# A change to a kernel

A Trainium2 kernel in raw Bass. Each change is traced through the code before it is run; then its result is given, and at the end why.

## The inputs

From the reference program:

~~~python
D_MODEL = 1024
BATCH = 1
SEQ = 256
DEPTH = 2
HEAD_DIM = 64
ROPE_THETA = 10000.0
RET_HEADS = 4
RET_DK = 64
RET_DV = 64
RET_CHUNK = 128
SWA_Q_HEADS = 6
SWA_KV_HEADS = 2
SWA_WINDOW = 128
SWA_BLOCK = 128
MLA_HEADS = 6
MLA_Q_RANK = 384
MLA_KV_RANK = 256
MLA_NOPE = 64
MLA_ROPE = 32
MLA_V = 64
MLA_BLOCK = 128
RET_W = RET_HEADS * RET_DV
SWA_W = SWA_Q_HEADS * HEAD_DIM
MLA_W = MLA_HEADS * MLA_V
D_MIX = RET_W + SWA_W + MLA_W
IN_SIZES = (
    RET_HEADS * RET_DK,
    RET_HEADS * RET_DK,
    RET_W,
    RET_W,
    SWA_Q_HEADS * HEAD_DIM,
    SWA_KV_HEADS * HEAD_DIM,
    SWA_KV_HEADS * HEAD_DIM,
    MLA_Q_RANK,
    MLA_KV_RANK,
    MLA_ROPE,
)
IN_COLS = sum(IN_SIZES)
N_EXPERTS = 16
N_GROUPS = 4
EXPERTS_PER_GROUP = N_EXPERTS // N_GROUPS
TOP_K = 2
D_EXPERT = 256
DEEPNORM_ALPHA = (2 * DEPTH) ** 0.25
DEEPNORM_BETA = (8 * DEPTH) ** -0.25
LN_EPS = 1e-5
RMS_EPS = 1e-6
NEG_INF = -1e30
N_HEADS = 8
N_KV_HEADS = 2
GQA_GROUP = N_HEADS // N_KV_HEADS
def setup_inputs(seed=0):
    out = dict(first_inputs(seed))
    for name, value in second_inputs(seed + 1).items():
        if name != "x":
            out[name + "_2"] = value
    return out
def setup_inputs(seed=0):
    import zlib
    import numpy as np
    out = dict(_drawn_inputs(seed))
    spreads = {}
    factors = {'ret_gn_w': 8.0,
     'swa_sinks': 8.0,
     'mla_q_norm_w': 5.607,
     'mla_kv_norm_w': 5.541,
     'b_gate_2': 8.0,
     'attn_sink_2': 23.925}
    for name, (base, spread) in spreads.items():
        noise = np.random.default_rng([zlib.crc32(name.encode()), seed]).standard_normal(out[name].shape)
        drawn = base * np.exp(spread * noise) if base else spread * noise
        out[name] = __import__('jax').numpy.asarray(drawn.astype(out[name].dtype))
    for name, factor in factors.items():
        out[name] = (out[name] * factor).astype(out[name].dtype)
    return out
~~~

## The kernel

This version passes the check below. Parts that the changes do not touch are left out, as marked.

~~~python
import numpy as np
import concourse.bass as bass
from concourse import mybir
from contextlib import ExitStack
F32 = mybir.dt.float32
F32R = mybir.dt.float32r
I32 = mybir.dt.int32
ACT = mybir.ActivationFunctionType
ALU = mybir.AluOpType
AX = mybir.AxisListType
P = 128
T = 256
NC = T // P
D = 1024
DK = D // P
DEPTH = 2
# ... lines 17 to 27 left out
NE, FE = 16, 256
# ... lines 29 to 34 left out
RING = 3
# ... lines 36 to 38 left out
S1_UQ, S1_UKV, S1_RQ, S1_OUT = 6, 8, 10, 14
S1 = S1_OUT + 4
# ... lines 41 to 63 left out
def _constants():
# ... lines 65 to 99 left out
    for w in POOLS:
        lo, hi = np.clip(t - w // 2, 0, T), np.clip(t + w // 2, 0, T)
# ... lines 102 to 117 left out
def job_table(jobs):
    at, count, release = {}, {}, []
    for n, (name, signal) in enumerate(jobs):
        at.setdefault(name, n)
        count[signal] = count.get(signal, 0) + 1
        release.append((signal, count[signal]))
    return at, release
AT1, RELEASE1 = job_table(JOBS1)
# ... lines 126 to 131 stand in the diff
    def after(self, l, n):
        return l * self.per_layer + (n + self.first)
def program(nc, a, out):
    ctx = ExitStack()
    with ctx:
        def sb(name, shape, dt=F32):
            return ctx.enter_context(nc.sbuf_tensor("sb_" + name, shape, dt))
        def signal(name, per_layer=0, first=0):
            return Signal(ctx.enter_context(nc.semaphore(name)), per_layer, first)
# ... lines 141 to 147 left out
        lat_hi = sb("lat_hi", [P, 5, T], F32R)
        lat_lo = sb("lat_lo", [P, 5, T], F32R)
        act_hi, act_lo = lat_hi[:, 0:2, :], lat_lo[:, 0:2, :]
        last_hi, last_lo = lat_hi[:, 2:4, :], lat_lo[:, 2:4, :]
        zero = sb("zero", [1, 512], F32R)
# ... lines 153 to 160 stand in the diff
        sinks2 = sb("sinks2", [P, DEPTH, AH])
        nsink = sb("nsink", [P, 2 * AH])
        rbias = sb("rbias", [P, 16])
        poolw = sb("poolw", [P, 4, P])
        half = sb("half", [P, 16])
        rw = sb("rw", [P, DK * NE + 16])
# ... lines 167 to 171 left out
        with ExitStack() as turn:
            proj = turn.enter_context(nc.sbuf_tensor("sb_proj", [P, NC, IN2], F32))
            arena = turn.enter_context(nc.sbuf_tensor("sb_arena", [P, 11584], F32))
        unit_work = sb("unit_work", [P, 2 * NC * FE])
# ... lines 176 to 182 stand in the diff
        pair_y = [tuple((y[:, p % 2, :] if p < PAIRS - 2 else late[p % 2]) for y, late in ((y_hi, xs_out[0]), (y_lo, xs_out[1])))
                  for p in range(PAIRS)]
        xg = sb("xg", [P, 2, DK, 8 * CAP])
        of_slot = [lat_hi[:, p, :] if p < 5 else lat_lo[:, p - 5, :] for p in range(PAIRS)]
        xg_flat = xg[:, :, :, :].rearrange("p h k n -> p (h k n)")
        moe = [None] * MOE_RING + [xg[:, 1, 4 * i:4 * i + 4, :].rearrange("p k n -> p (k n)") for i in range(MOE_FIRST)]
        for slots, own in ((RAW_SLOT, slabs[0:3]), (WHI_SLOT, slabs[3:6]), (WLO_SLOT, slabs[6:9])):
# ... lines 190 to 195 stand in the diff
        ident = c("ident")
        def carve(start):
# ... lines 198 to 222 left out
        normed = proj[:, :, GB:GB + D]
        by_k = lambda t: t.rearrange("p (k q) -> p k q", k=DK)
# ... lines 225 to 250 left out
        lrstd = take(2)
        scores = take(32).rearrange("p (c e) -> p c e", c=NC)
        biased = take(32).rearrange("p (c e) -> p c e", c=NC)
        order = take(32).rearrange("p (g n) -> p g n", g=8)
        gscore, ghot = take(8), take(8)
        hot = take(32).rearrange("p (c e) -> p c e", c=NC)
# ... lines 257 to 262 left out
        bank = [ctx.enter_context(nc.psum_tensor(f"bank{i}", [P, 512], F32)) for i in range(8)]
        TPB = 4
# ... lines 265 to 267 left out
        def ybank(ch, n):
            return bank[2 * ch + n]
# ... lines 270 to 273 left out
        x_in = [signal(f"x_in{ch}") for ch in range(NC)]
        ident_in, block_in, block2_in = signal("ident_in"), signal("block_in"), signal("block2_in")
        cols_in, small_in, zero_set, set_up = signal("cols_in"), signal("small_in"), signal("zero_set"), signal("set_up")
# ... lines 277 to 282 stand in the diff
        moe_in = [signal(f"moe_in{i}", 16 * moe_uses(i)) for i in range(MOE_RING + MOE_FIRST)]
        F = {}
        for name, n, first in (
            ("x_ready", 4, 2), ("cols", 1, 0), ("cur", 1, 0), ("opT", 8, 0), ("op_hi", 4, 0), ("op_lo", 4, 0),
            ("blk_c0", 5, 0), ("proj", 10, 0), ("ss_raw", 4, 0), ("ssq", 1, 0), ("rstd", 1, 0), ("latT", 3, 0),
            ("lat_hi", 3, 0), ("lat_lo", 3, 0), ("mla_q", 4, 0), ("mla_kv", 8, 0),
            ("sk2", 1, 0), ("mla_rot", 1, 0), ("ret_rot", 1, 0),
            ("job", len(JOBS1), 0), ("copied", 23, 0), ("masked", 12, 0), ("weighted", 4, 0),
# ... lines 291 to 297 stand in the diff
            ("done_a", MOE // 2, MOE // 2), ("done_b", MOE // 2, MOE // 2), ("y0_a", PAIRS, 0), ("y0_b", PAIRS, 0),
            ("y_hi", 2 * PAIRS, 0), ("y_lo", 2 * PAIRS, 0), ("y", 4, 0), ("turned", 4, 0), ("xT2", 4, 0),
        ):
            F[name] = signal("f_" + name, n, first)
# ... lines 302 to 315 left out
        def slab_number(base, per_layer, l, j):
            return l * per_layer + (j + base)
        def halves(buffers, first, second):
            return [[t[:, o:o + n] for t in buffers] for o, n in ((0, first), (HALF, second))]
        def split_hi(act, raw_count, number, slot, first=HALF, second=HALF, parts=(0, 1)):
            for i, (r, h) in enumerate(halves((raw[slot], whi[slot]), first, second)):
                if i not in parts:
                    continue
                if i == 0:
                    act.wait_ge(slab_done.sem, number + 1)
# ... lines 326 to 337 left out
        def moe_done(engine, l, s, layers_ago=0):
            done = F["done_b" if s % 2 else "done_a"]
# ... lines 340 to 351 left out
        def _(sp):
# ... lines 353 to 400 left out
                    sp.dma_start(table[:, i, :], a[name][bass.ds(l, 1), :].to_broadcast([P, D])).then_inc(F["table"].sem, 16)
# ... lines 402 to 430 left out
                expert_slab(MOE_FIRST + XT_SLOT, lambda: sp.wait_ge(F["logit"].sem, F["logit"].after(l, 8)))
                for i, name in enumerate(("ln2_g", "ln2_b")):
                    sp.wait_ge(F["ln1"].sem, F["ln1"].after(l, 4))
                    sp.dma_start(table[:, i, :], a[name][bass.ds(l, 1), :].to_broadcast([P, D])).then_inc(F["table"].sem, 16)
# ... lines 435 to 460 left out
            for l in range(DEPTH):
# ... lines 462 to 480 left out
                if l == DEPTH - 1:
                    sp.wait_ge(G["gate_in"].sem, G["gate_in"].after(l, 8))
                    sp.dma_start(table[:, 0, :], a["final_norm_2"].rearrange("(o n) -> o n", o=1).to_broadcast([P, D])).then_inc(block2_in.sem, 16)
                ffn(l, S2_FFN2, a["ffn2_w1_2"], a["ffn2_w3_2"], a["ffn2_w2_2"])
            for ch in range(NC):
                for nh, done in enumerate((final_a, final_d) if ch == 0 else (final_d, final_a)):
                    sp.wait_ge(done.sem, ch + 1)
                    cols_of = slice(512 * nh, 512 * nh + 512)
                    sp.dma_start(out[0, ch * P:ch * P + P, cols_of], normed[:, ch, cols_of]).then_inc(stored.sem, 16)
            sp.wait_ge(stored.sem, 64)
        @block.gpsimd
        def _(pool):
            nc.gpsimd.memset(half[:], -0.5)
            nc.gpsimd.memset(zero[:].bitcast(F32), 0.0).then_inc(zero_set.sem, 1)
            pool.sem_inc(lo_made.sem, 2 * RING)
            pool.sem_inc(slab_done.sem, RING)
            pool.sem_inc(F["done_a"].sem, MOE // 2)
            pool.sem_inc(F["done_b"].sem, MOE // 2)
            nc.gpsimd.memset(rw[:, DK * NE:], 0.0)
            small_loads = (
# ... lines 501 to 503 left out
                (rbias[:], a["router_bias"].rearrange("(o n) -> o n", o=1).to_broadcast([P, 16])),
                (rw[:, 0:DK * NE].rearrange("p (k n) -> p k n", k=DK), a["router_w"].rearrange("(k p) n -> p k n", p=P)),
            )
            for ch in range(NC):
# ... lines 508 to 514 stand in the diff
                pool.dma_start(dst, src).then_inc(small_in.sem, 16)
            pool.wait_ge(small_in.sem, 16 * len(small_loads))
            pool.sem_inc(set_up.sem, 1)
            pool.wait_ge(lo_made.sem, 2 * S1_UQ + 2 * RING)
            pool.dma_start(per_block[:], a["constants"][:, COMMON:COMMON + PER_BLOCK]).then_inc(block_in.sem, 16)
            def rotate(x1, x2, cos, sin, t1, t2):
                tt = nc.gpsimd.tensor_tensor
                tt(t1, x1, sin, ALU.mult)
                tt(t2, x2, sin, ALU.mult)
                pool.drain()
                tt(x1, x1, cos, ALU.mult)
                tt(x2, x2, cos, ALU.mult)
                pool.drain()
                tt(x1, x1, t2, ALU.subtract)
                tt(x2, x2, t1, ALU.add)
                pool.drain()
            def heads(view, h, d, tab, n):
                return view.rearrange("p (h d) -> p h d", d=d)
            for l in range(DEPTH):
                pool.wait_ge(F["ssq"].sem, F["ssq"].after(l, 1))
                nc.gpsimd.tensor_tensor(mla_rstd, ssq, half[:, 0:4], ALU.pow).then_inc(F["rstd"].sem, 1)
                pool.wait_ge(F["proj"].sem, F["proj"].after(l, 6))
# ... lines 537 to 540 left out
                pool.drain()
                pool.sem_inc(F["sk2"].sem, 1)
                pool.wait_ge(F["mla_q"].sem, F["mla_q"].after(l, 4))
                pool.wait_ge(F["mla_kv"].sem, F["mla_kv"].after(l, 8))
# ... lines 545 to 554 left out
                pool.drain()
                pool.sem_inc(F["mla_rot"].sem, 1)
                pool.wait_ge(F["proj"].sem, F["proj"].after(l, 8))
# ... lines 558 to 563 left out
                pool.sem_inc(F["ret_rot"].sem, 1)
                pool.wait_ge(F["ret_var"].sem, F["ret_var"].after(l, 1))
                nc.gpsimd.tensor_tensor(gn[:, 16:24], gn[:, 8:16], half[:, 0:8], ALU.pow).then_inc(F["ret_rstd"].sem, 1)
# ... lines 567 to 572 stand in the diff
            for ch in range(NC):
                pool.wait_ge(F["x_ready"].sem, F["x_ready"].after(DEPTH, 2 * ch - 2))
                pool.sem_inc(G["x_ready"].sem, 1)
            def rms(l, stage):
                pool.wait_ge(G["ss"].sem, G["ss"].after(l, stage + 1))
# ... lines 578 to 580 left out
            pool.wait_ge(G["ss"].sem, G["ss"].after(0, 1))
            nc.gpsimd.tensor_tensor(rms2[:, 1:2], ss2[:, 1:2], half[:, 0:1], ALU.pow).then_inc(G["rstd"].sem, 1)
            for l in range(DEPTH):
# ... lines 584 to 586 left out
                pool.wait_ge(G["proj"].sem, G["proj"].after(l, 4))
# ... lines 588 to 596 left out
                pool.drain()
                pool.sem_inc(G["rot"].sem, 1)
# ... lines 599 to 603 left out
        def _(pe):
            pe.wait_ge(zero_set.sem, 1)
            pe.wait_ge(ident_in.sem, 16)
            def wait(S, name, l, n):
                pe.wait_ge(S[name].sem, S[name].after(l, n))
# ... lines 609 to 641 left out
                    i.then_inc(S["opT"].sem, 1)
            def kept_busy(times, n, src, b=TPB):
                for _ in range(times):
                    nc.tensor.matmul(bank[b][:, 0:n], ident, src, start=True, stop=True)
# ... lines 646 to 689 left out
            def open_residual(ch, halves_of=range(2)):
                for nh in halves_of:
                    nc.tensor.matmul(ybank(ch, nh)[:, :], c("alpha"), x[:, ch, 512 * nh:512 * nh + 512], start=True, stop=False)
# ... lines 693 to 712 left out
            class Jobs:
# ... lines 714 to 721 left out
                def done(self, i):
# ... lines 723 to 732 left out
            for l in range(DEPTH):
# ... lines 734 to 756 left out
                if l == 0:
                    kept_busy(5, P, ident)
                x_transposed(0)
                if l == 0:
                    block1(0, 0, x_ready((0, 2), (0, 2)), first_half=True)
# ... lines 762 to 769 stand in the diff
                    o = CQ + t * P
                    for ch in range(NC):
                        i = nc.tensor.transpose(bank[4 + t // 2][:, (t % 2) * T + ch * P:(t % 2) * T + ch * P + P], proj[:, ch, o:o + P], ident)
# ... lines 773 to 778 left out
                for h in range(2):
# ... lines 780 to 789 left out
                    i.then_inc(slab_done.sem, 1)
# ... lines 791 to 887 left out
                for tiles, ready in (((2, 3), 2), ((0, 1), 5)):
                    wait(F, "mix_lo", l, ready)
                    for ch in range(NC):
                        for t in tiles:
                            tok = slice(ch * P, ch * P + P)
# ... lines 893 to 933 stand in the diff
                def count(out, last):
                    nc.tensor.matmul(out, ones, hot[:, 0, :], start=True, stop=False)
                    return nc.tensor.matmul(out, last, hot[:, 1, :], start=False, stop=True)
                nc.tensor.matmul(b[:, 0:NE], before, hot[:, 0, :], start=True, stop=True)
                count(b[:, NE:2 * NE], before).then_inc(F["ranked"].sem, 1)
                count(bank[5][:, 0:NE], ones).then_inc(F["counted"].sem, 1)
                kept_busy(1, 512, const[:, 0:512], 7)
                wait(F, "sized", l, 1)
                size = pe.value_load(overflow[0:1, 0:1], min_val=0, max_val=T)
                def gather(half, k, b, ch):
                    to = in_slot[:, ch, 8 * half:8 * half + 8, :].rearrange("p e n -> p (e n)")
                    nc.tensor.matmul(b[:, :], xs_hi[:, ch, k, :], to, start=ch == 0, stop=False)
                    return nc.tensor.matmul(b[:, :], xs_lo[:, ch, k, :], to, start=False, stop=ch == 1)
                def early_gather():
                    wait(F, "xs_lo", l, 2)
                    wait(F, "in_slot", l, 1)
                    for k in range(4):
                        gather(0, k, gather_bank(k), 0)
                    wait(F, "xs_lo", l, 3)
                    wait(F, "in_slot", l, 2)
                    for k in range(4):
                        gather(0, k, gather_bank(k), 1).then_inc(F["gathered"].sem, 1)
                    wait(F, "xs_lo", l, 4)
                    for k, (name, n) in zip(range(4, DK), (("xg_a", 1), ("xg_d", 1), ("xg_a", 2), ("xg_a", 3))):
                        wait(F, name, l, n)
                        gather(0, k, gather_bank(k), 0)
                        gather(0, k, gather_bank(k), 1).then_inc(F["gathered"].sem, 1)
                def expert_slabs(s):
                    for n in (s, s + 1):
                        slot, use = moe_place(n)
                        pe.wait_ge(moe_in[slot].sem, moe_in[slot].after(l, 16 * (use + 1)))
                    return [moe[moe_place(n)[0]] for n in (s, s + 1)]
                streams = (slice(0, CAP), slice(CAP, P))
                done = ("done_a", "done_b")
                def pair_up(p):
# ... lines 969 to 972 left out
                    for h in range(2):
                        w = expert_slabs(up_slab(p, h))
                        for k in range(4):
# ... lines 976 to 979 left out
                            for e, r in enumerate(streams):
# ... lines 981 to 983 left out
                                if k == 3:
                                    i.then_inc(F[done[e]].sem, 1)
# ... lines 986 to 1026 left out
                def scatter(p, ch, nh):
                    wait(F, "y_lo", l, 2 * p + nh + 1)
                    hi, lo = (y[:, 512 * nh:512 * nh + 512] for y in pair_y[p])
# ... lines 1030 to 1118 left out
            for l in range(DEPTH):
# ... lines 1120 to 1136 left out
                        i.then_inc(G["opT"].sem, 1)
# ... lines 1138 to 1232 left out
                        i.then_inc(G["opT"].sem, 1)
# ... lines 1234 to 1250 left out
                for i in range(4):
                    h, nh = i // 2, i % 2
                    hi, lo = ((lat_hi, lat_lo), (op_hi, op_lo))[h]
# ... lines 1254 to 1265 left out
        def _(act):
            def wait(S, name, l, n):
                act.wait_ge(S[name].sem, S[name].after(l, n))
# ... lines 1269 to 1273 left out
            def units_hi(S, l, base, per_layer, j0, count, n0, col, more=True, second=lambda: None):
# ... lines 1275 to 1279 left out
                def silu(u, last_slab, chunks=range(NC)):
                    for ch in chunks:
# ... lines 1282 to 1285 left out
                        nc.scalar.activation(sg[:, ch, :], bank[HB + ch][:, 0:FE], ACT.Silu,
                                             scale=1.0 if col is None else col(ch)).then_inc(S["sg"].sem, 1)
# ... lines 1288 to 1313 left out
            for l in range(DEPTH):
# ... lines 1315 to 1381 left out
                for h in range(2):
                    act.wait_ge(slab_done.sem, slab_number(0, S1, l, S1_UQ + h) + 1 + RING)
                    for ch in range(NC):
                        nc.scalar.activation(proj[:, ch, MQ + 288 * h:MQ + 288 * h + 288], bank[2 + 4 * h + ch][:, 0:288], ACT.Copy,
                                             scale=mla_rstd[:, ch:ch + 1]).then_inc(F["mla_q"].sem, 1)
# ... lines 1387 to 1404 left out
                for n, h in enumerate(MLA_ORDER):
                    wait(F, "job", l, AT1["T_mla"] + n + 1)
                    nc.scalar.activation(mla_t[0:MD, h:h + MH + 1:MH, :], bank[4 + (AT1["T_mla"] + n) % 4][0:MD, :].rearrange("p (n t) -> p n t", n=2),
                                         ACT.Copy).then_inc(F["copied"].sem, 1)
# ... lines 1409 to 1416 left out
                act.drain()
# ... lines 1418 to 1424 left out
                def routing_out(n):
                    wait(F, "opT", l, 4 + n + 1)
                    ch, h = n // 2, n % 2
                    nc.scalar.activation(xT[:, 4 * h:4 * h + 4, ch * P:ch * P + P], bank[4 + n][:, :].rearrange("p (k t) -> p k t", k=4),
                                         ACT.Copy).then_inc(F["xT_a"].sem, 1)
                def logit_out(ch):
                    wait(F, "logit", l, 4 * ch + 4)
# ... lines 1432 to 1446 stand in the diff
                    wait(F, "gathered", l, k + 1)
                    nc.scalar.activation(xg[:, 0, k, :], gather_bank(k)[:, :], ACT.Copy).then_inc(F["xg_a"].sem, 1)
# ... lines 1449 to 1455 left out
                def down_hi(p, nh):
# ... lines 1457 to 1462 left out
                    nc.scalar.activation(pair_y[p][0][:, 512 * nh:512 * nh + 512], bank[6 + nh][:, :], ACT.Copy).then_inc(F["y_hi"].sem, 1)
                with act.If(size > CAP):
                    for n in range(4):
                        wait(F, "turned", l, n + 1)
                        ch, h = n // 2, n % 2
                        nc.scalar.activation(xT2[:, 4 * h:4 * h + 4, ch * P:ch * P + P], bank[4 + n][:, :].rearrange("p (k t) -> p k t", k=4),
                                             ACT.Copy).then_inc(F["xT2"].sem, 1)
# ... lines 1470 to 1480 left out
                    act.sem_inc(F["xT2"].sem, 4)
# ... lines 1482 to 1496 left out
            for l in range(DEPTH):
# ... lines 1498 to 1503 left out
                def operand_hi_k(stage, banks=TPB):
                    for n in range(4):
                        wait(G, "opT", l, (0, 4, 12)[stage] + n + 1)
                        for k in range(2):
                            t = 2 * n + k
                            i = nc.scalar.activation(op_hi[:, t, :], bank[banks + n][:, k * T:k * T + T], ACT.Copy,
                                                     scale=cur2[:, 8 * stage + t:8 * stage + t + 1])
# ... lines 1511 to 1629 left out
        def _(dve):
            tt, ts, stt = nc.vector.tensor_tensor, nc.vector.tensor_scalar, nc.vector.scalar_tensor_tensor
            def wait(S, name, l, n):
                dve.wait_ge(S[name].sem, S[name].after(l, n))
# ... lines 1634 to 1637 left out
            def slab_is_done(number):
                dve.wait_ge(slab_done.sem, number + 1 + RING)
# ... lines 1640 to 1673 left out
            def scaled_lo(ch, halves_of=range(2)):
                for h in halves_of:
                    dve.wait_ge(part_hi.sem, 2 * ch + h + 1)
                    for k in range(4):
                        if k == 2:
                            dve.wait_ge(G["op_hi"].sem, G["op_hi"].after(0, 2 * ch + h + 1))
# ... lines 1680 to 1693 left out
            for l in range(DEPTH):
                if l == 0:
                    for h, (made, lo) in enumerate(((first_hi, first_lo), (hi_made, lo_made))):
                        dve.wait_ge(made.sem, 1)
                        tile_of = slice(512 * h, 512 * h + 512)
                        tt(wlo[0][:, tile_of], raw[0][:, tile_of], whi[0][:, tile_of].bitcast(F32), ALU.subtract).then_inc(lo.sem, 1)
                        operand_lo_c(F, l, h, TPB, ((0, h),))
                    lo1(0, 0, (1,))
                operand_lo_c(F, l, 2, TPB, ((1, 0), (1, 1)))
                for j in range(1 if l == 0 else 2, 6):
                    if j < RING:
# ... lines 1705 to 1711 stand in the diff
                    layer_columns(0, VECTORS2, cur2, 7 * DEPTH).then_inc(G["cur"].sem, 1)
                dve.wait_ge(set_up.sem, 1)
# ... lines 1714 to 1719 stand in the diff
                ts(ssq[:, 0:2], ss_raw1[:, 0:2], 1.0 / 384, RMS_EPS, ALU.mult, ALU.add)
                ts(ssq[:, 2:4], ss_raw1[:, 2:4], 1.0 / 256, RMS_EPS, ALU.mult, ALU.add).then_inc(F["ssq"].sem, 1)
                for n, tiles in enumerate(((0, 1), (2, 3), (4,))):
# ... lines 1723 to 1729 left out
                def mask(group, n, seg, scale, name):
                    wait(F, "job", l, n + 1)
                    m = c(name).unsqueeze(1).to_broadcast([P, 3, P])
                    stt(out=s1[:, group % 2, :, seg * P:seg * P + P], in0=bank[4 + n % 4][:, 0:384].rearrange("p (h n) -> p h n", h=3),
                        scalar=scale, in1=m, op0=ALU.mult, op1=ALU.add).then_inc(F["masked"].sem, 1)
                def maxima(group):
                    b = group % 2
                    dve.drain()
                    o = 8 * b
                    row_max(negm[:, o:o + 3], s1[:, b, :, 0:P])
                    nc.vector.tensor_reduce(negm[:, o + 3:o + 6], s1[:, b, :, P:3 * P], axis=AX.X, op=ALU.max, negate=True) \
                        if group < 2 else \
                        nc.vector.tensor_reduce(negm[:, o + 3:o + 6], s1[:, b, :, P:3 * P], axis=AX.X, op=ALU.max, negate=True).then_inc(F["negm"].sem, 1)
                    if group < 2:
                        dve.drain()
# ... lines 1745 to 1791 left out
                for h in range(RH):
                    n = AT1["s_ret"] + h
                    wait(F, "job", l, n + 1)
                    tt(ret_w[:, h, :], bank[4 + n % 4][:, 0:384], decay[:, h, :], ALU.mult).then_inc(F["weighted"].sem, 1)
# ... lines 1796 to 1803 left out
                dve.drain()
                ts(gn[:, 0:8], gn[:, 0:8], 1.0 / HD, None, ALU.mult)
                dve.drain()
                tt(heads(rot1), o, by_head(0), ALU.subtract).then_inc(F["ret_out"].sem, 1)
                dve.drain()
                tt(rot2, rot1, rot1, ALU.mult)
                dve.drain()
                nc.vector.tensor_reduce(gn[:, 8:16], heads(rot2), axis=AX.X, op=ALU.add)
                dve.drain()
                ts(gn[:, 8:16], gn[:, 8:16], 1.0 / HD, LN_EPS, ALU.mult, ALU.add).then_inc(F["ret_var"].sem, 1)
                wait(F, "silu_g", l, 1)
                tt(ret_c, ret_c, proj[:, :, RG:RG + 256], ALU.mult)
                dve.drain()
                wait(F, "ret_rstd", l, 1)
                tt(heads(rot1), heads(rot1), by_head(16), ALU.mult).then_inc(F["ro"].sem, 1)
                mix_lo(2, AT1["o_mla"], 5, 2)
                mix_lo(3, AT1["o_mla"] + 1, 7, 1)
                mix_lo(4, AT1["T_ro"], 0, 2, True)
# ... lines 1822 to 1828 stand in the diff
                            there(ch, nh)
                            nc.vector.bn_stats(stats[:, ch, 6 * nh:6 * nh + 6], ybank(ch, nh)[:, :])
                            if ch and between is not None:
                                between(nh)
                        dve.drain()
                        nc.vector.bn_aggr(mv[:, ch, :], stats[:, ch, :])
                        dve.drain()
                        ts(lve[:, ch:ch + 1], mv[:, ch, 1:2], LN_EPS, None, ALU.add).then_inc(F["ln_var"].sem, 1)
                        for nh in range(2):
                            cols_of = slice(512 * nh, 512 * nh + 512)
                            stt(out=x[:, ch, cols_of], in0=ybank(ch, nh)[:, :], scalar=mv[:, ch, 0:1], in1=table[:, 0, cols_of],
# ... lines 1840 to 1864 stand in the diff
                def ranks(v, groups, diff, beats, out):
                    n = [P, groups, 4, 4]
                    least = c("beat4").rearrange("p (i j) -> p i j", i=4).unsqueeze(1).to_broadcast(n)
                    step(tt(diff, v.unsqueeze(2).to_broadcast(n), v.unsqueeze(3).to_broadcast(n), ALU.subtract))
# ... lines 1869 to 1875 left out
                step(nc.vector.tensor_reduce(gscore, off_diagonal, axis=AX.XY, op=ALU.max))
                by_chunk = lambda t: t.rearrange("p (c g) -> p c g", c=NC)
                ranks(by_chunk(gscore), NC, above[:, 0:NC, :, :], beats[:, 0:NC, :, :], order[:, 0:NC, :])
                step(ts(by_chunk(ghot), order[:, 0:NC, :], 1.0, None, ALU.is_lt))
                ranks(grouped, 8, above, beats, order)
                stt(out=hot.rearrange("p c (g n) -> p (c g) n", g=4), in0=order, scalar=2.0, in1=ghot.unsqueeze(2).to_broadcast([P, 8, 4]),
                    op0=ALU.is_lt, op1=ALU.mult).then_inc(F["hot"].sem, 1)
                wait(F, "ranked", l, 1)
                stt(out=slot_of, in0=bank[4][:, 0:2 * NE].rearrange("p (c e) -> p c e", c=NC), scalar=1.0, in1=hot, op0=ALU.add, op1=ALU.mult)
                wait(F, "counted", l, 1)
                nc.vector.tensor_reduce(overflow[:], bank[5][:, 0:NE], axis=AX.X, op=ALU.max).then_inc(F["sized"].sem, 1)
                dve.drain()
                def slots(half, ch):
                    n = [P, 8, CAP]
                    tt(in_slot[:, ch, 8 * half:8 * half + 8, :], c("slot").unsqueeze(1).to_broadcast(n),
                       slot_of[:, ch, 8 * half:8 * half + 8].unsqueeze(2).to_broadcast(n), ALU.is_equal).then_inc(F["in_slot"].sem, 1)
# ... lines 1892 to 1904 left out
                dve.drain()
# ... lines 1906 to 1910 left out
                dve.drain()
# ... lines 1912 to 1918 left out
                def down_lo(p, nh):
                    wait(F, "y_hi", l, 2 * p + nh + 1)
                    hi, lo = (y[:, 512 * nh:512 * nh + 512] for y in pair_y[p])
# ... lines 1922 to 2146 left out
            def scaled(ch, nh):
                cols_of = slice(512 * nh, 512 * nh + 512)
                tt(normed[:, ch, cols_of], x[:, ch, cols_of], table[:, 0, cols_of], ALU.mult).then_inc(final_scaled.sem, 1)
# ... lines 2150 to 2188 left out
~~~

## The check

Each version is built for the chip and then run in the instruction-level simulator with its race detector on. The run must end, and the outputs must be finite and agree with the reference within bounds. A version can fail by a data race, a semaphore race, a deadlock, NaN or inf, wrong values, a read of memory that it has not written, or a refusal by the build. The simulator fills memory that was never written with NaN and refuses most reads of bytes that still belong to an earlier tile. The race detector takes semaphore waits and drains, with what follows from them, as order. Queue order serves between TensorE's matmuls and transposes, except in the row-tile case below; on another engine it does not order a compute instruction's write after an earlier compute instruction's read, whatever the distance. It also counts as data races, when nothing orders them, two engines on one PSUM bank and 32-partition quadrant, reads included; two matmuls from different row tiles of one tiling mode into one bank and quadrant; and two Pool instructions in which different Q7 cores both read or both write the same 16 partitions, the cores being counted from each operand's start partition. A wait on an engine's compute instruction covers its earlier compute instructions. Most reads of SBUF or PSUM bytes last written under another tensor's name are refused, padding included.

## Change 1, to the kernel above

~~~diff
--- before.py
+++ after.py
@@ -126,6 +126,8 @@
 AT2, RELEASE2 = job_table(JOBS2)
 VECTORS1 = (("mla_q_norm_w", 3), ("mla_kv_norm_w", 2), ("ret_gn_w", 2))
 VECTORS2 = (("ffn1_norm_2", 8), ("mix_norm_2", 8), ("ffn2_norm_2", 8), ("pool_scale_2", 4))
+NORM1 = (("ln1_g", DK), ("ln1_b", DK))
+COLS = 35 * DEPTH
 class Signal:
     def __init__(self, sem, per_layer, first=0):
         self.sem, self.per_layer, self.first = sem, per_layer, first
@@ -153,8 +155,8 @@
         const = sb("const", [P, COMMON])
         per_block = sb("per_block", [P, PER_BLOCK])
         table = sb("table", [P, 2, D])
-        rows_of = sb("rows_of", [35 * DEPTH, P])
-        cols = sb("cols", [P, 35 * DEPTH])
+        rows_of = sb("rows_of", [COLS + 2 * DK * DEPTH, P])
+        cols = sb("cols", [P, COLS])
         cur1 = sb("cur1", [P, 7])
         cur2 = sb("cur2", [P, 28])
         sinks = sb("sinks", [P, DEPTH, SWH])
@@ -176,7 +178,7 @@
         xT = sb("xT", [P, DK, T])
         with ExitStack() as taken:
             xs_hi, xs_lo = (taken.enter_context(nc.sbuf_tensor("sb_" + name, [P, NC, DK, P], F32R)) for name in ("xs_hi", "xs_lo"))
-        xT2, _ = sb("xT2", [P, DK, T]), sb("under_xs_lo", [P, DK, T])
+        xT2, sums_of = sb("xT2", [P, DK, T]), sb("sums_of", [P, NC, D])
         in_slot = sb("in_slot", [P, NC, NE, CAP], F32R)
         y_hi, y_lo = (t[:, :, :].rearrange("p (b k) t -> p b (k t)", b=2) for t in (op_hi, op_lo))
         xs_out = [[t[:, b, :, :].rearrange("p k q -> p (k q)") for b in range(2)] for t in (xs_hi, xs_lo)]
@@ -190,6 +192,12 @@
             for i, t in zip(slots, own):
                 moe[i] = t
         moe[BLOCK_SLOT], moe[XT_SLOT] = per_block, xT[:, :, :].rearrange("p k t -> p (k t)")
+        rw_tiles = rw[:, 0:DK * NE].rearrange("p (k n) -> p k n", k=DK)
+        by_layer = poolw[:].rearrange("p a b -> p (a b)")
+        rw_of = [by_layer[:, DK * NE * l:DK * NE * l + DK * NE + NE] for l in range(DEPTH)]
+        rw_g = [t[:, 0:DK * NE].rearrange("p (k n) -> p k n", k=DK) for t in rw_of]
+        rw_b = [by_layer[:, DK * NE * DEPTH:DK * NE * (DEPTH + 1)].rearrange("p (k n) -> p k n", k=DK), rw_tiles]
+        tails, rw_sums = by_layer[:, 384:384 + DEPTH * NE], by_layer[:, 416:416 + 2 * DEPTH * NE]
         def c(name):
             o, n = CONST[name]
             return const[:, o:o + n]
@@ -277,6 +285,7 @@
         stored = signal("stored")
         raw_in = [[signal(f"raw_in{i}_{half}") for half in range(2)] for i in range(RING)]
         hi_made, lo_made, slab_done = signal("hi_made"), signal("lo_made"), signal("slab_done")
+        rw_summed, rw_total, rw_centred = signal("rw_summed"), signal("rw_total"), signal("rw_centred")
         first_hi, first_lo = signal("first_hi"), signal("first_lo")
         part_hi, part_lo = signal("part_hi"), signal("part_lo")
         first_ss, first_rstd = signal("first_ss"), signal("first_rstd")
@@ -291,7 +300,7 @@
             ("mix_hi", 5, 0), ("mix_lo", 5, 0), ("ret_out", 1, 0), ("negm", 4, 0), ("exped", 4, 0),
             ("probs", 4, 0), ("silu_g", 1, 0), ("ret_var", 1, 0), ("ret_rstd", 1, 0), ("ro", 1, 0),
             ("mix_c0", 2, 0), ("ln_var", 4, 0), ("ln_rstd", 4, 0), ("ln1", 4, 0), ("table", 64, 0),
-            ("xT_a", 3, 0), ("xT_d", 1, 0), ("logit", 8, 0), ("logit_out", 2, 0), ("folded", 2, 0), ("routed", 1, 0),
+            ("sums_out", 4, 0), ("xT_a", 4, 0), ("logit", 8, 0), ("logit_out", 2, 0), ("folded", 2, 0), ("scaled", 1, 0), ("logits", 1, 0), ("routed", 1, 0),
             ("hot", 1, 0), ("counted", 1, 0), ("ranked", 1, 0), ("sized", 1, 0), ("in_slot", 4, 0), ("xs_hi", 2, 0), ("xs_lo", 4, 0),
             ("gathered", 2 * DK, 0), ("xg_a", 4, 0), ("xg_d", 12, 0), ("gates", 1, 0), ("slot", PAIRS, 0), ("of_slot", PAIRS, 0),
             ("sg", PAIRS, 0), ("a", PAIRS, 0), ("aT", PAIRS, 0), ("aT_out", PAIRS, 0),
@@ -508,7 +517,7 @@
                 pool.wait_ge(x_in[ch].sem, 16)
                 pool.sem_inc(F["x_ready"].sem, 1)
             r = 0
-            for name, n in VECTORS1 + VECTORS2:
+            for name, n in VECTORS1 + VECTORS2 + NORM1:
                 pool.dma_start(rows_of[r:r + DEPTH * n, :], a[name].rearrange("l (k p) -> (l k) p", p=P)).then_inc(cols_in.sem, 16)
                 r += DEPTH * n
             for dst, src in small_loads:
@@ -567,6 +576,18 @@
                 for n in range(4):
                     pool.wait_ge(F["ln_var"].sem, F["ln_var"].after(l, n + 1))
                     nc.gpsimd.tensor_tensor(lrstd[:, n % 2:n % 2 + 1], lve[:, n % 2:n % 2 + 1], half[:, 0:1], ALU.pow).then_inc(F["ln_rstd"].sem, 1)
+                    if n == 1:
+                        pool.drain()
+                        pool.wait_ge(F["scaled"].sem, F["scaled"].after(l, 1))
+                        for nh in range(2):
+                            v, cols_of = x[:, 1, 512 * nh:512 * nh + 512], slice(512 * nh, 512 * nh + 512)
+                            nc.gpsimd.scalar_tensor_tensor(out=v, in0=v, scalar=lrstd[:, 1:2], in1=table[:, 1, cols_of],
+                                                           op0=ALU.mult, op1=ALU.add).then_inc(F["ln1"].sem, 1)
+                        pool.wait_ge(F["xs_hi"].sem, F["xs_hi"].after(l, 1))
+                        for h in range(2):
+                            lo, hi = (t[:, 0, 4 * h:4 * h + 4, :] for t in (xs_lo, xs_hi))
+                            v = x[:, 0, 512 * h:512 * h + 512].rearrange("p (q j) -> p j q", j=4)
+                            nc.gpsimd.tensor_tensor(lo, v, hi.bitcast(F32), ALU.subtract).then_inc(F["xs_lo"].sem, 1)
                 moe_done(pool, l, last_use(BLOCK_SLOT))
                 block = slice(COMMON, COMMON + PER_BLOCK) if l < DEPTH - 1 else slice(COMMON + PER_BLOCK, COMMON + 2 * PER_BLOCK)
                 pool.dma_start(per_block[:], a["constants"][:, block]).then_inc(block_in.sem, 16)
@@ -762,8 +783,8 @@
                 else:
                     slabs_by_chunk(num(0), 0, lambda ch: bank[ch][:, :], F["blk_c0"], x_ready((0, DK - 2), (0, DK - 1)), False)
                 block1(1, 2)
-                pe.wait_ge(cols_in.sem, 16 * (len(VECTORS1) + len(VECTORS2)))
-                n = 35 * DEPTH
+                pe.wait_ge(cols_in.sem, 16 * (len(VECTORS1) + len(VECTORS2) + len(NORM1)))
+                n = COLS + 2 * DK * DEPTH
                 nc.tensor.transpose(bank[7][:, 0:n], rows_of[:, :], ident[0:n, 0:n]).then_inc(F["cols"].sem, 1)
                 wait(F, "proj", l, 4)
                 for t in range(5):
@@ -893,41 +914,49 @@
                             i = products(ybank(ch, 0)[:, :], op_hi[:, t, tok], op_lo[:, t, tok], *tile(S1_OUT % RING, 512, 2, t, 0, 512), False, False)
                 i.then_inc(slab_done.sem, 1)
                 slab(num(S1_OUT + 1), (S1_OUT + 1) % RING, 512, range(4), lambda ch: ybank(ch, 1)[:, :], False, False)
+                if l == 0:
+                    pe.wait_ge(rw_summed.sem, 1)
+                    nc.tensor.matmul(bank[4][:, 0:2 * DEPTH * NE], c("ones"), rw_sums, start=True, stop=True).then_inc(rw_total.sem, 1)
+                def routing_transposes(ch, halves_of=range(2)):
+                    for h in halves_of:
+                        wait(F, "sums_out", l, 2 * ch + h + 1)
+                        for k in range(4):
+                            i = nc.tensor.transpose(bank[4 + 2 * ch + h][:, k * P:k * P + P], by_k(sums_of[:, ch, :])[:, 4 * h + k, :], ident)
+                        i.then_inc(F["opT"].sem, 1)
                 for ch in range(NC):
                     for nh in range(2):
                         if ch == 0:
                             slab_ready(num(S1_OUT + 2 + nh))
+                        elif nh == 1:
+                            if l == 0:
+                                pe.wait_ge(rw_centred.sem, 1)
+                            routing_transposes(0)
                         for k in range(4):
                             tok = slice(ch * P, ch * P + P)
                             i = products(ybank(ch, nh)[:, :], op_hi[:, 4 + k, tok], op_lo[:, 4 + k, tok],
                                          *tile((S1_OUT + 2 + nh) % RING, 512, 2, k, 0, 512), False, k == 3)
                         i.then_inc(F["mix_c0"].sem if ch == 0 else slab_done.sem, 1)
-                def routing_transposes(ch):
-                    for h in range(2):
-                        wait(F, "ln1", l, 2 * ch + h + 1)
-                        for k in range(4):
-                            i = nc.tensor.transpose(bank[4 + 2 * ch + h][:, k * P:k * P + P], by_k(x[:, ch, :])[:, 4 * h + k, :], ident)
-                        i.then_inc(F["opT"].sem, 1)
                 def router(ch):
                     for k in range(DK):
                         if k % 4 == 0:
-                            wait(F, *((("xT_a", l, 1), ("xT_a", l, 2)), (("xT_a", l, 3), ("xT_d", l, 1)))[ch][k // 4])
+                            wait(F, "xT_a", l, 2 * ch + k // 4 + 1)
                         r = slice(32 * (k % 4), 32 * (k % 4) + 32)
-                        i = nc.tensor.matmul(bank[4 + 2 * ch][r, 0:P], rw[:, NE * k:NE * k + 32], xT[:, k, ch * P:ch * P + P], start=k < 4, stop=k >= 4)
+                        i = nc.tensor.matmul(bank[4 + 2 * ch][r, 0:P], rw_of[l][:, NE * k:NE * k + 32], xT[:, k, ch * P:ch * P + P], start=k < 4, stop=k >= 4)
                         if k >= 4:
                             i.then_inc(F["logit"].sem, 1)
                 def fold(ch):
                     wait(F, "logit_out", l, ch + 1)
                     nc.tensor.matmul(bank[5][:, NE * ch:NE * ch + NE], logits_t[:, ch, :], c("fold"), start=True, stop=True).then_inc(F["folded"].sem, 1)
-                routing_transposes(0)
+                routing_transposes(1)
                 router(0)
+                router(1)
+                fold(0)
+                fold(1)
+                wait(F, "ln1", l, 2)
                 open_residual(0)
-                routing_transposes(1)
-                fold(0)
-                router(1)
-                fold(1)
+                wait(F, "ln1", l, 4)
                 open_residual(1)
-                kept_busy(3, 512, const[:, 0:512])
+                kept_busy(2, 512, const[:, 0:512])
                 wait(F, "hot", l, 1)
                 b = bank[4]
                 before, ones = c("before"), c("ones")
@@ -1432,15 +1461,28 @@
                     nc.scalar.activation(logits_t[:, ch, :], bank[4 + 2 * ch][:, 0:P], ACT.Copy).then_inc(F["logit_out"].sem, 1)
                 def token_hi(ch):
                     nc.scalar.activation(tiles_of(xs_hi[:, ch, :, :]), by_slab(x[:, ch, :]), ACT.Copy).then_inc(F["xs_hi"].sem, 1)
+                def sums_out(ch, nh):
+                    if ch == 0:
+                        wait(F, "mix_c0", l, nh + 1)
+                    else:
+                        act.wait_ge(slab_done.sem, slab_number(0, S1, l, S1_OUT + 2 + nh) + 1 + RING)
+                    nc.scalar.activation(sums_of[:, ch, 512 * nh:512 * nh + 512], ybank(ch, nh)[:, :], ACT.Copy).then_inc(F["sums_out"].sem, 1)
                 nc.scalar.preload_act_table(ACT.Sigmoid)
+                sums_out(0, 0)
+                sums_out(0, 1)
+                sums_out(1, 0)
                 routing_out(0)
                 routing_out(1)
+                sums_out(1, 1)
+                routing_out(2)
+                routing_out(3)
                 logit_out(0)
+                logit_out(1)
+                wait(F, "logits", l, 1)
+                nc.scalar.activation(scores, biased, ACT.Sigmoid).then_inc(F["routed"].sem, 1)
+                wait(F, "ln1", l, 2)
                 token_hi(0)
-                routing_out(2)
-                logit_out(1)
-                wait(F, "folded", l, 2)
-                nc.scalar.activation(scores.rearrange("p c e -> p (c e)"), bank[5][:, 0:32], ACT.Sigmoid).then_inc(F["routed"].sem, 1)
+                wait(F, "ln1", l, 4)
                 token_hi(1)
                 nc.scalar.preload_act_table(ACT.Silu)
                 for k in range(0, DK, 2):
@@ -1705,7 +1747,7 @@
                         moe_done(dve, l, last_use(WLO_SLOT[j]), 1)
                     lo1(l, j)
                 wait(F, "cols", l, 1)
-                nc.vector.tensor_copy(cols[:], bank[7][:, 0:35 * DEPTH])
+                nc.vector.tensor_copy(cols[:], bank[7][:, 0:COLS])
                 dve.drain()
                 layer_columns(l, VECTORS1, cur1, 0)
                 if l == DEPTH - 1:
@@ -1714,6 +1756,14 @@
                 if l == 0:
                     for n in range(3):
                         nc.vector.tensor_copy(pick[:, n * P:n * P + P], ident)
+                    for i, weighed in enumerate((rw_g, rw_b)):
+                        for n in range(DEPTH):
+                            o = COLS + DK * (DEPTH * i + n)
+                            tt(weighed[n], rw_tiles, bank[7][:, o:o + DK].unsqueeze(2).to_broadcast([P, DK, NE]), ALU.mult)
+                    dve.drain()
+                    for n, t in enumerate((*rw_g, *rw_b)):
+                        i = nc.vector.tensor_reduce(rw_sums[:, NE * n:NE * n + NE], t.rearrange("p k e -> p e k"), axis=AX.X, op=ALU.add)
+                    i.then_inc(rw_summed.sem, 1)
                 ts(nsink[:, 0:12].rearrange("p (c h) -> p c h", c=NC), sinks[:, bass.ds(l, 1), :].to_broadcast([P, NC, SWH]),
                    -1.0, None, ALU.mult).then_inc(F["cur"].sem, 1)
                 wait(F, "ss_raw", l, 4)
@@ -1822,7 +1872,7 @@
                 lo1(l, 15)
                 lo1(l, 16)
                 lo1(l, 17)
-                def layer_norm(n0, there, done, between=None):
+                def layer_norm(n0, there, done, between=None, last=None):
                     wait(F, "table", l, 16 * (n0 + 2))
                     for ch in range(NC):
                         for nh in range(2):
@@ -1840,25 +1890,32 @@
                                 op0=ALU.subtract, op1=ALU.mult)
                         dve.drain()
                         wait(F, "ln_rstd", l, n0 + ch + 1)
+                        if ch and last is not None:
+                            last()
+                            break
                         for nh in range(2):
                             v, cols_of = x[:, ch, 512 * nh:512 * nh + 512], slice(512 * nh, 512 * nh + 512)
                             stt(out=v, in0=v, scalar=lrstd[:, ch:ch + 1], in1=table[:, 1, cols_of],
                                 op0=ALU.mult, op1=ALU.add).then_inc(F[done].sem, 1)
-                def mixed(ch, nh):
-                    if ch == 0:
-                        wait(F, "mix_c0", l, nh + 1)
-                    else:
-                        slab_is_done(slab_number(0, S1, l, S1_OUT + 2 + nh))
-                layer_norm(0, mixed, "ln1")
+                if l == 0:
+                    dve.wait_ge(rw_total.sem, 1)
+                    for n in range(DEPTH):
+                        stt(out=rw_g[n], in0=bank[4][:, NE * n:NE * n + NE].unsqueeze(1).to_broadcast([P, DK, NE]), scalar=-1.0 / D, in1=rw_g[n],
+                            op0=ALU.mult, op1=ALU.add)
+                    nc.vector.tensor_copy(tails, bank[4][:, DEPTH * NE:2 * DEPTH * NE]).then_inc(rw_centred.sem, 1)
+                def logits():
+                    dve.sem_inc(F["scaled"].sem, 1)
+                    wait(F, "folded", l, 2)
+                    for ch in range(NC):
+                        i = stt(out=biased[:, ch, :], in0=bank[5][:, NE * ch:NE * ch + NE], scalar=lrstd[:, ch:ch + 1],
+                                in1=tails[:, NE * l:NE * l + NE], op0=ALU.mult, op1=ALU.add)
+                    i.then_inc(F["logits"].sem, 1)
+                layer_norm(0, lambda ch, nh: wait(F, "sums_out", l, 2 * ch + nh + 1), "ln1", last=logits)
                 def token_lo(ch, h):
                     wait(F, "xs_hi", l, ch + 1)
                     lo, hi = (t[:, ch, 4 * h:4 * h + 4, :] for t in (xs_lo, xs_hi))
                     v = x[:, ch, 512 * h:512 * h + 512].rearrange("p (q j) -> p j q", j=4)
                     tt(lo, v, hi.bitcast(F32), ALU.subtract).then_inc(F["xs_lo"].sem, 1)
-                wait(F, "opT", l, 8)
-                nc.vector.tensor_copy(xT[:, 4:8, P:T], bank[7][:, :].rearrange("p (k t) -> p k t", k=4)).then_inc(F["xT_d"].sem, 1)
-                token_lo(0, 0)
-                token_lo(0, 1)
                 wait(F, "routed", l, 1)
                 def step(i):
                     dve.drain()
~~~

### Trace

1. Diff inventory, in order.
   - Constants: `NORM1` and `COLS = 70`.
   - `rows_of` grows to 70 + 32 = 102 partitions. `cols` stays at 70 columns.
   - `under_xs_lo` becomes `sums_of`, [P, 2, 1024].
   - Views of `poolw` (512 columns): `rw_of`, `rw_g`, `rw_b[0]`, `tails`, `rw_sums`. `rw_b[1]` is `rw_tiles`, a view of `rw`.
   - Semaphores `rw_summed`, `rw_total`, `rw_centred`; `sums_out`, `scaled`, `logits`; `xT_a` becomes 4 and `xT_d` goes.
   - Pool: two more row loads; at n == 1 it takes over the second chunk's LN tail and `token_lo(0, *)`.
   - PE: wider transpose into bank 7, the `ones` matmul into bank 4, transposes of `sums_of`, reordered router.
   - ACT: `sums_out`, all four `routing_out`, sigmoid from `biased`.
   - DVE: weighed router weights, sums, centring, `logits()`, fewer `ln1` and `xs_lo` increments.

2. Columns. `VECTORS1` fills 14 rows and `VECTORS2` fills 56, so `ln1_g` starts at row 70 and `ln1_b` at 86. `o = COLS + DK * (DEPTH * i + n)` gives 70, 78, 86, 94, ending at 102. The PE wait is now 16 * 8 = 128, matching 3 + 4 + 2 - 1 = 8? The tuples hold 3, 4 and 2 entries, so this is 9 loads and a wait of 144. `cols_in` gets 9 increments of 16, so the two agree. The transpose output is 102 fp32 columns, inside one bank.

3. `poolw` layout. `rw_g[0]` is 0:128, `rw_g[1]` is 128:256, `rw_b[0]` is 256:384, `tails` is 384:416 and `rw_sums` is 416:480. `rw_of[1]` is 128:272; at k = 7 it reads 16 columns of `rw_b[0]`, finite by then and only feeding rows that hold discarded values, as with the padding of `rw`. When the real `poolw` is loaded is among the lines left out.

4. Algebra. sum(x·g·W) minus mean(x)·sum(g·W), times rstd, plus sum(b·W) is the LN followed by the router. The code subtracts total/D from every weight, which gives the same term. `ones` sums the 128 partitions and the reduce sums the eight k. The values hold.

5. The new DVE block, by hand at l = 0:
   - i=0, n=0: writes `rw_g[0]`, reads `rw_tiles` and bank 7 70:78.
   - i=0, n=1: writes `rw_g[1]`, reads `rw_tiles`.
   - i=1, n=0: writes `rw_b[0]`, reads `rw_tiles`.
   - i=1, n=1: `rw_b[1]` is `rw_tiles`; this writes `rw[:, 0:128]` and reads it.

   Question: what orders the fourth write after the reads of the first three? The body of the loop is only `tt(weighed[n], rw_tiles, ..., ALU.mult)`. The `dve.drain()` stands after both loops, and no semaphore wait lies between. The check states that queue order on an engine other than TensorE does not order a write after an earlier read, whatever the distance. All 512 bytes per partition of `rw_tiles` are both read by three instructions and written by the fourth. In-place reading within the fourth is one instruction and harmless, but the three earlier reads are unordered against its write. Elsewhere the code drains in this situation: `rotate` drains between `tt(t2, x2, sin...)` and `tt(x1, x1, cos...)`. This one remains open, and is met in layer 0 on every schedule.

6. After that drain, four reduces write `rw_sums` and the last increments `rw_summed`; PE waits 1 before the `ones` matmul. The centring `stt` rewrites `rw_g` after `rw_total`, which follows `rw_summed`, so the reduces' reads are covered. The `tails` copy carries `rw_centred`, and PE waits for it before `routing_transposes(0)` writes bank 4. That chain closes.

7. Bank 4 before the `ones` matmul: PE has passed `mix_lo` 5, so the mixing tiles are out of the banks as far as the printed waits show. Banks 4 to 7 in router: `router(0)` writes bank 4 after `xT_a` 1, `fold` writes bank 5 after `logit_out`, later than `xT_a` 2, and `router(1)` writes bank 6 after `xT_a` 3. ACT and DVE share `ybank`, but DVE waits on `sums_out` of that half before `bn_stats`, and `open_residual` waits on `ln1` 2 and 4.

8. `sums_of` lies over the bytes of `xs_lo`. Pool writes `xs_lo` chunk 0 after `xs_hi` 1; ACT issues `token_hi(0)` after `logits`, which follows `folded` 2, hence all transposes of `sums_of`. Each is written under its own name before its reads. No conflict here.

9. Deadlock check. DVE raises `scaled`, then waits `folded` 2. PE reaches it through `sums_out` 4, `xT_a` 4 and `logit_out` 2, none needing Pool's LN tail. ACT then gets `logits`, and Pool gets `scaled` and `xs_hi`. No cycle appears. `ln1` has two producers, but DVE's first two precede a drain before `scaled`, so a wait for 2 is met only by DVE.

10. `xs_lo` has two producers too. Pool gives the chunk 0 increments after `xs_hi` 1. DVE's `token_lo(1, h)` waits `xs_hi` 2, and ACT needs only `ln1` 4 for that; Pool raises `ln1` before its subtractions. Nothing printed makes DVE's increment follow Pool's two, so PE's wait for 2 could be met by one from each. The call lines of `token_lo(1, *)` are left out, so this is a likely semaphore race, and it would come later in the layer.

11. Weighing. Step 5 is on printed lines, comes early in layer 0 and does not depend on timing. Step 10 comes later and depends partly on hidden lines. The forecast is a data race on `rw`: the fourth `tt` writes `rw_tiles` while the three earlier reads of it are unordered.

Verdict before the run: it fails with a data race (chance of passing: 5 in 100).

### Result

The version was refused by the build.

~~~text
ValueError: I-1010: Engine Pool is invalid for TensorScalarPtr instruction. Must be DVE. A scalar_tensor_tensor runs only on the Vector engine (DVE), and the compiler refuses the program. Use nc.vector.scalar_tensor_tensor
  line 2243, in kernel: program(nc, aps, out)
  line 500, in program: @block.gpsimd
  line 584, in _: nc.gpsimd.scalar_tensor_tensor(out=v, in0=v, scalar=lrstd[:, 1:2], in1=table[:, 1, cols_of],
~~~

## Trying a fix

The build refuses `nc.gpsimd.scalar_tensor_tensor` in the new `n == 1` branch: it lowers to TensorScalarPtr, which engine Pool does not have. The line came with moving the second chunk's scale and shift to Pool. This repair keeps the same product and sum there. `nc.gpsimd.tensor_tensor`, which Pool already runs, can multiply by `lrstd[:, 1:2]` broadcast over 512 columns, then add `table[:, 1, cols_of]`. The sum reads the product, so a wait or an explicit drain must part them; the drain chosen here also closes the reads of `lrstd` before a later `pow` rewrites it. Moving the work back to DVE would undo the change. No other printed Pool line has this form. The patch also closes step 5 (drains between weighings) and step 10, likely reached, by making `token_lo` wait for Pool's two `xs_lo` counts.

~~~diff
--- before.py
+++ after.py
@@ -582,6 +582,7 @@
                         for nh in range(2):
                             v, cols_of = x[:, 1, 512 * nh:512 * nh + 512], slice(512 * nh, 512 * nh + 512)
-                            nc.gpsimd.scalar_tensor_tensor(out=v, in0=v, scalar=lrstd[:, 1:2], in1=table[:, 1, cols_of],
-                                                           op0=ALU.mult, op1=ALU.add).then_inc(F["ln1"].sem, 1)
+                            nc.gpsimd.tensor_tensor(v, v, lrstd[:, 1:2].to_broadcast([P, 512]), ALU.mult)
+                            pool.drain()
+                            nc.gpsimd.tensor_tensor(v, v, table[:, 1, cols_of], ALU.add).then_inc(F["ln1"].sem, 1)
                         pool.wait_ge(F["xs_hi"].sem, F["xs_hi"].after(l, 1))
                         for h in range(2):
@@ -1759,4 +1760,5 @@
                     for i, weighed in enumerate((rw_g, rw_b)):
                         for n in range(DEPTH):
+                            dve.drain()
                             o = COLS + DK * (DEPTH * i + n)
                             tt(weighed[n], rw_tiles, bank[7][:, o:o + DK].unsqueeze(2).to_broadcast([P, DK, NE]), ALU.mult)
@@ -1913,4 +1915,5 @@
                 layer_norm(0, lambda ch, nh: wait(F, "sums_out", l, 2 * ch + nh + 1), "ln1", last=logits)
                 def token_lo(ch, h):
+                    wait(F, "xs_lo", l, 2)
                     wait(F, "xs_hi", l, ch + 1)
                     lo, hi = (t[:, ch, 4 * h:4 * h + 4, :] for t in (xs_lo, xs_hi))
~~~

Pool now issues only `tensor_tensor`, and `ln1` still receives four increments a layer. The weighing that overwrites `rw` follows a drain. DVE's `xs_lo` counts follow Pool's; Pool needs only `scaled` and `xs_hi` 1, both available before `token_lo(1, *)`, so no cycle appears, provided no left-out line calls `token_lo(0, *)`. Risks that remain are the left-out load of `poolw`, left-out users of the banks, and routing ties moved by the new arithmetic. Passing looks more likely than not. Chance of passing: 72 in 100.

The patched version passed the check.

The build accepts the Pool call and the patched version passes, though it was not run on a chip. The patch cures the fault. At least three of the four weighing drains are unneeded. The wait in `token_lo` makes DVE's increments follow Pool's two, which PE's wait for 2 requires. Neither addition was tested alone. "Pool now issues only `tensor_tensor`" is false: it also issues `memset` and DMAs. That no left-out line calls `token_lo(0, *)` was a condition that the printed lines do not settle, and neither do they show when `poolw` is loaded.

## Why change 1 failed

The rule comes from the build's message: a fused `scalar_tensor_tensor` belongs to the Vector engine alone. Before the change, the second chunk's scale and shift ran through `stt` in `layer_norm`, and `stt` is bound to `nc.vector.scalar_tensor_tensor`. Neither values nor order of events matter; the build stops at the refused instruction, so no simulation of this version took place.

On a chip. The build refuses this version, so no program exists and nothing reaches a chip.

The trace in hindsight. No step tested whether the added Pool call is legal. Step 1 reduced it to "takes over the second chunk's LN tail", and step 9 considered only its semaphores. The call was printed in full. The printed Pool code otherwise computes with `tensor_tensor` and `memset`, and the printed `stt` is bound to the Vector engine; that should have raised the question of engine.

Step 5 expected a data race on `rw_tiles` and step 11 made it the forecast, which was the wrong kind of failure: the build refused the version before any simulation. No printed line of the failing version orders the fourth write after the earlier reads. The patched version puts a drain before each weighing.

Step 10 named mixed `xs_lo` increments from Pool and DVE as likely. The patched version makes DVE wait for two counts before it adds its own, so its increments come after those that the wait for 2 counts. The form without that wait was never simulated, so no run shows whether it would have been reported. Step 2 first wrote a wait of 128 and corrected it to 144, which is right.

To carry over. When a change moves a fused `scalar_tensor_tensor` from the Vector engine to another queue, check that the engine accepts that instruction before tracing its semaphores.
